# A change to a kernel

A Trainium2 kernel in raw Bass. Each change is traced through the code before it is run; then its result is given, and at the end why.

## The inputs

From the reference program:

~~~python
D_MODEL = 1024
BATCH = 1
SEQ = 256
DEPTH = 2
N_EVEN = (DEPTH + 1) // 2
N_ODD = DEPTH // 2
EPS = 1e-6
ATTN_WIDTH = D_MODEL // 2
CONV_WIDTH = D_MODEL // 2
DA_HEADS = 4
DA_HEAD_DIM = ATTN_WIDTH // (2 * DA_HEADS)
DA_V_DIM = 2 * DA_HEAD_DIM
Q_BLOCK = 128
CONV_KERNEL = 31
CONV_GROUPS = 8
AB_IN_WIDTH = 3 * ATTN_WIDTH + 2 * CONV_WIDTH
HGRN_HEADS = 8
HGRN_KDIM = D_MODEL // HGRN_HEADS
HGRN_VDIM = D_MODEL // HGRN_HEADS
HGRN_CHUNK = 32
HGRN_IN_WIDTH = 4 * D_MODEL
FFN_DENSE = 2816
N_EXPERTS = 8
TOP_K = 2
FFN_EXPERT = 3584
kernel_name = 'hybrid_diffattn_conformer_hgrn2_moe'
_drawn_inputs = setup_inputs
def setup_inputs(seed: int = 0) -> dict:
    key = jax.random.key(seed)
    ks = jax.random.split(key, 22)
    def normal(k, shape, scale):
        return jax.random.normal(k, shape, jnp.float32) * scale
    def gain(k, shape):
        return 1.0 + normal(k, shape, 0.02)
    return {
        'x': normal(ks[0], (BATCH, SEQ, D_MODEL), 1.0),
        'mix_norm': gain(ks[1], (DEPTH, D_MODEL)),
        'ffn_norm': gain(ks[2], (DEPTH, D_MODEL)),
        'ab_w_in': normal(ks[3], (N_EVEN, D_MODEL, AB_IN_WIDTH), D_MODEL ** -0.5),
        'ab_w_out': normal(ks[4], (N_EVEN, ATTN_WIDTH + CONV_WIDTH, D_MODEL), (ATTN_WIDTH + CONV_WIDTH) ** -0.5),
        'da_q_gain': gain(ks[5], (N_EVEN, DA_HEAD_DIM)),
        'da_k_gain': gain(ks[6], (N_EVEN, DA_HEAD_DIM)),
        'da_lambda': normal(ks[7], (N_EVEN, 4, DA_HEAD_DIM), 0.1),
        'da_subln': gain(ks[8], (N_EVEN, DA_V_DIM)),
        'conv_dw': normal(ks[9], (N_EVEN, CONV_KERNEL, CONV_WIDTH), CONV_KERNEL ** -0.5),
        'conv_dw_bias': normal(ks[10], (N_EVEN, CONV_WIDTH), 0.01),
        'conv_gn_gain': gain(ks[11], (N_EVEN, CONV_WIDTH)),
        'conv_gn_bias': normal(ks[12], (N_EVEN, CONV_WIDTH), 0.01),
        'hgrn_w_in': normal(ks[13], (N_ODD, D_MODEL, HGRN_IN_WIDTH), D_MODEL ** -0.5),
        'hgrn_lb_logits': normal(ks[14], (N_ODD, HGRN_HEADS * HGRN_KDIM), 0.5),
        'hgrn_norm': gain(ks[15], (N_ODD, D_MODEL)),
        'hgrn_w_out': normal(ks[16], (N_ODD, D_MODEL, D_MODEL), D_MODEL ** -0.5),
        'ffn_w_in': normal(ks[17], (N_EVEN, D_MODEL, 2 * FFN_DENSE), D_MODEL ** -0.5),
        'ffn_w_out': normal(ks[18], (N_EVEN, FFN_DENSE, D_MODEL), FFN_DENSE ** -0.5),
        'moe_router': normal(ks[19], (N_ODD, D_MODEL, N_EXPERTS), D_MODEL ** -0.5),
        'moe_w_in': normal(ks[20], (N_ODD, N_EXPERTS, D_MODEL, 2 * FFN_EXPERT), D_MODEL ** -0.5),
        'moe_w_out': normal(ks[21], (N_ODD, N_EXPERTS, FFN_EXPERT, D_MODEL), FFN_EXPERT ** -0.5),
    }
def setup_inputs(seed=0):
    import zlib
    import numpy as np
    out = dict(_drawn_inputs(seed))
    spreads = {}
    factors = {'da_k_gain': 9.224,
     'conv_dw_bias': 3.763,
     'conv_gn_gain': 13.393,
     'conv_gn_bias': 26.574,
     'hgrn_norm': 28.762,
     'da_subln': 6.353,
     'ffn_norm': 6.685}
    for name, (base, spread) in spreads.items():
        noise = np.random.default_rng([zlib.crc32(name.encode()), seed]).standard_normal(out[name].shape)
        drawn = base * np.exp(spread * noise) if base else spread * noise
        out[name] = __import__('jax').numpy.asarray(drawn.astype(out[name].dtype))
    for name, factor in factors.items():
        out[name] = (out[name] * factor).astype(out[name].dtype)
    return out
~~~

## The kernel

This version passes the check below. Parts that the changes do not touch are left out, as marked.

~~~python
import math
from contextlib import ExitStack
import concourse.bass as bass
from concourse import mybir
ALU = mybir.AluOpType
ACT = mybir.ActivationFunctionType
AX = mybir.AxisListType
F32 = mybir.dt.float32
F32R = mybir.dt.float32r
BF16 = mybir.dt.bfloat16
I8 = mybir.dt.int8
I32 = mybir.dt.int32
P = 128
T = 256
TT = T // P
D = 1024
KC = D // P
UC = 256
UNIT = KC * UC
OC = UNIT // D
R = 6
S = 3
POOL_FROM, POOL_TO = 3, 13
EPS = 1e-6
HEADS = 4
HD = 64
TAPS = 31
PE_TAPS = 6
# ... lines 29 to 34 left out
U_AB_OUT, N_OUT = 10, 4
U_FFN = 14
FFN_STEPS = 11
U_HG_IN, N_HG_IN = U_FFN + 3 * FFN_STEPS, 16
U_HG_OUT = U_HG_IN + N_HG_IN
U_MOE = U_HG_OUT + N_OUT
# ... lines 41 to 43 left out
HG_ORDER = [1024 + 256 * i for i in range(4)] + [256 * i for i in range(4)] \
    + [3072 + 256 * i for i in range(3)] + [2048 + 256 * i for i in range(4)] + [3072 + 256 * 3]
C_MIX, C_FFN, C_HN, C_LB, C_DWB, C_GG, C_GB, C_SUB, C_QG, C_KG = 0, 16, 32, 40, 48, 52, 56, 60, 61, 62
N_PAR = 63
# ... lines 48 to 53 stand in the diff
        def sb(name, shape, dt=F32):
            return ctx.enter_context(nc.sbuf_tensor(name, shape, dt))
        def sem(name):
            return ctx.enter_context(nc.semaphore(name))
        bank = ctx.enter_context(nc.psum_tensor("bank", [P, 8, 512], F32))
        raw = sb("raw", [P, R, UNIT])
        w_h = sb("w_h", [P, S, UNIT], F32R)
        w_l = sb("w_l", [P, S, UNIT], F32R)
        x = sb("x", [P, TT, D])
        xn = sb("xn", [P, TT, D])
        h_h = sb("h_h", [P, KC, T], F32R)
        h_l = sb("h_l", [P, KC, T], F32R)
        ident = sb("ident", [P, P])
        ones = sb("ones", [P, P])
        mean_all = sb("mean_all", [P, P])
        mean_64 = sb("mean_64", [P, P])
        before = sb("before", [P, P])
        slot_no = sb("slot_no", [P, 2, P])
        expert_no = sb("expert_no", [P, NE])
# ... lines 73 to 79 stand in the diff
        flag = sb("flag", [P, 1], I32)
        warm = sb("warm", [P, 16])
        ident_h = sb("ident_h", [P, P], BF16)
        span = sb("span", [P, 5, 2, P], F32R)
        lmask = sb("lmask", [P, 7, P], I8)
        def phase(items):
            made = []
            with ExitStack() as inner:
                for n, shape, dt in items:
                    made.append(inner.enter_context(nc.sbuf_tensor(n, shape, dt)))
            return made
        (par_rows, dw_rows, lam_rows, lam_prod, lam, ident_b, mask_b, conv_in, conv_y, sig, q_raw, sq, rs, q_t, k_t, v_n,
         p_0, p_1, w_t, smx, nmx, ssum, rsum) = phase([
            ("par_rows", [P, P], F32), ("dw_rows", [P, P], F32), ("lam_rows", [P, 4, HD], F32), ("lam_prod", [P, 2, HD], F32),
            ("lam", [P, 8], F32), ("ident_b", [P, P], BF16), ("mask_b", [P, P], BF16),
            ("conv_in", [P, 4, TAPS - 1 + T], F32), ("conv_y", [P, 4, T], F32),
            ("sig", [P, 512], F32), ("q_raw", [P, 4, 512], F32), ("sq", [P, 2, 512], F32), ("rs", [P, 2, 512], F32),
            ("q_t", [P, HEADS, T], F32), ("k_t", [P, HEADS, T], F32), ("v_n", [P, TT, 512], F32),
            ("p_0", [P, 2, HEADS, P], F32), ("p_1", [P, 2, HEADS, T], F32), ("w_t", [P, HEADS, 384], F32),
# ... lines 99 to 102 left out
        key_t, qry_t, val_n, lf_h, lf_l, att, dq, dk, decay, lb = phase([
            ("key_t", [P, HH, T], F32), ("qry_t", [P, HH, T], F32), ("val_n", [P, TT, D], F32),
            ("lf_h", [P, TT, D], F32R), ("lf_l", [P, TT, D], F32R), ("att", [P, HH, 3, P], F32),
            ("dq", [P, 2, 512], F32), ("dk", [P, 2, 512], F32), ("decay", [P, 2, 512], F32), ("lb", [P, 5, HH], F32)])
        (gain_row, x_g, x_b, logit_t, logit, pick, rank, comb, sel, scat, hs_h, hs_l, m_silu, m_act, ma_h, ma_l,
         y_h, y_l) = phase([
            ("gain_row", [P, D], F32), ("x_g", [P, TT, D], F32), ("x_b", [P, 3, TT, D], BF16), ("logit_t", [NE, T], F32),
# ... lines 110 to 112 left out
            ("sel", [P, 2, P], BF16), ("scat", [P, T], F32R),
            ("hs_h", [P, KC, P], F32R), ("hs_l", [P, KC, P], F32R), ("m_silu", [P, UC], F32), ("m_act", [P, UC], F32),
            ("ma_h", [P, 2, UC], F32R), ("ma_l", [P, 2, UC], F32R), ("y_h", [P, D], F32R), ("y_l", [P, D], F32R)])
        diag = w_t[:].rearrange("p h (a t) -> p (h a) t", t=P)
        gate_t = xn[:].rearrange("p a (b t) -> p (a b) t", t=T)
# ... lines 118 to 124 left out
        w_in = [sem(f"w_in{i}") for i in range(R)]
        w_high, w_used = sem("w_high"), sem("w_used")
        w_low, w_low_pool = sem("w_low"), sem("w_low_pool")
        x_in, par_in, lam_in, rout_in, gain_in = sem("x_in"), sem("par_in"), sem("lam_in"), sem("rout_in"), sem("gain_in")
# ... lines 129 to 135 stand in the diff
        qk_raw, qk_sq, qk_ms, qk_ln, qk_rs, q_n, v_cp = (sem(k) for k in "qk_raw qk_sq qk_ms qk_ln qk_rs q_n v_cp".split())
        s_sc, s_mx, s_nm, s_ex, s_rc, s_p0, s_w = (sem(k) for k in "s_sc s_mx s_nm s_ex s_rc s_p0 s_w".split())
        a_t, a_wt, a_o, a_sq, a_ms, a_ln, a_rs, a_of, a_h, a_l = (sem(f"a_{k}") for k in "t wt o sq ms ln rs of h l".split())
        g_m, g_c, g_sq, g_v, g_ln, g_rs, g_n, g_s, g_h, g_l = (sem(f"g_{k}") for k in "m c sq v ln rs n s h l".split())
        f_silu, f_mul, f_high, f_low = (sem(f"f_{k}") for k in "silu mul high low".split())
        hg_ev, hg_d, hg_ln, hg_t, hg_h, hg_l, hg_gg, hg_z = (sem(f"hg_{k}") for k in "ev d ln t h l gg z".split())
        hd, hd_cp, sp_d, sp_e, sp_m, sp_k, sp_s, sp_c0, sp_c1 = (sem(k) for k in "hd hd_cp sp_d sp_e sp_m sp_k sp_s sp_c0 sp_c1".split())
        o_o, o_sq, o_ms, o_ln, o_rs, o_n, o_g, o_h, o_l = (sem(f"o_{k}") for k in "o sq ms ln rs n g h l".split())
        r_high, r_low, r_lt, r_lc, r_lg, r_d, r_e, r_rank, r_flag = (sem(f"r_{k}") for k in "high low lt lc lg d e rank flag".split())
        x_gain, x_part = sem("x_gain"), sem("x_part")
        m_sel, m_gat, m_pt, m_scat, m_hh, m_hl = (sem(f"m_{k}") for k in "sel gat pt scat hh hl".split())
        m_si, m_mul, m_t, m_ah, m_al, m_yh, m_yl, m_sc, m_add = (sem(f"m_{k}") for k in "si mul t ah al yh yl sc add".split())
        stored = sem("stored")
        n_const = {}
        def in_cols(w):
            return w.rearrange("(c p) f -> p c f", p=P)
        def out_rows(w):
            return w.rearrange("(s c p) d -> s p c d", p=P, c=OC)
# ... lines 154 to 181 left out
        def split_high(act, u0, rounds=0):
            act.wait_ge(w_in[u0 % R], 16 * (u0 // R + 1) + 16 * rounds)
            if u0 >= S:
                act.wait_ge(w_used, u0 - S + 1 + R * rounds)
            act.activation(w_h[:, u0 % S, :], raw[:, u0 % R, :], ACT.Copy).then_inc(w_high, 1)
        def split_low(eng, u0, rounds=0):
            eng.wait_ge(w_high, u0 + 1 + R * rounds)
            eng.tensor_tensor(w_l[:, u0 % S, :], raw[:, u0 % R, :], w_h[:, u0 % S, :],
                              ALU.subtract).then_inc(w_low_pool if POOL_FROM <= u0 < POOL_TO else w_low, 1)
# ... lines 191 to 196 left out
        def _(pool):
            made = [0]
            def step(ins):
                made[0] += 1
                ins.then_inc(const, 1)
                pool.wait_ge(const, made[0])
            def select(view, pattern, base, cm, op=ALU.is_ge, fill=0.0):
                step(pool.affine_select(out=view, in_=view, compare_op=op, fill=fill, base=base, pattern=pattern,
# ... lines 205 to 210 stand in the diff
            with nc.allow_non_contiguous_dma(reason="small parameters, loaded once"):
                param_rows(pool, par_in_pool, (A["conv_dw_bias"], C_DWB), (A["conv_gn_gain"], C_GG), (A["conv_gn_bias"], C_GB))
                pool.dma_start(lam_rows[:], A["da_lambda"].rearrange("o a b -> o (a b)").to_broadcast([P, 4 * HD])).then_inc(lam_in, 16)
                pool.dma_start(router[:], A["moe_router"][0].rearrange("(c p) e -> p c e", p=P)).then_inc(rout_in, 16)
# ... lines 215 to 236 left out
            for u in range(POOL_FROM, POOL_TO):
                if u == POOL_TO - 1:
                    pool.wait_ge(par_cp, 2)
                    for c in range(2):
                        for k in range(PE_TAPS):
                            col = (TAPS - PE_TAPS + k) * 4 + 2 + c
                            pool.tensor_scalar(diag[:, c * PE_TAPS + k, :], ident[:], dw[:, col:col + 1], None, ALU.mult).then_inc(c_diag, 1)
# ... lines 244 to 261 left out
            def gate_gain(heads):
                for h in heads:
                    pool.tensor_scalar(gate_t[:, h, :], gate_t[:, h, :], par[:, C_HN + h:C_HN + h + 1], None,
                                       ALU.mult).then_inc(hg_gg, 1)
# ... lines 266 to 269 left out
            for g in range(GROUPS):
# ... lines 271 to 275 left out
                for li in range(2):
                    if 2 * p + li < 7:
                        h = LEVELS[2 * p + li]
                        ins = pool.tensor_tensor(half_of(level_of(dk, g, li), h, 0), half_of(k, h, 0),
                                                 half_of(level_of(decay, g, li), h, 0), ALU.mult)
                    elif tt == 0:
                        ins = pool.tensor_tensor(level_of(dk, g, li), k, level_of(decay, g, li), ALU.mult)
                ins.then_inc(sp_k, 1)
            pool.wait_ge(hg_ev, 20)
            gate_gain((HH - 2, HH - 1))
            pool.wait_ge(o_ms, 4)
# ... lines 287 to 293 stand in the diff
                    pool.wait_ge(x_part, 2 * part + tt + 1)
                    dst = x_g[:, tt, :] if part == 0 else x_b[:, 2, tt, :]
                    pool.tensor_tensor(dst, x_g[:, tt, :], x_b[:, part, tt, :], ALU.subtract).then_inc(x_gain, 1)
        @block.sync
        def _(sp):
            for tt in range(TT):
                sp.dma_start(x[:, tt, :], A["x"][0, tt * P:(tt + 1) * P, :]).then_inc(x_in, 16)
            sp.wait_ge(const, n_const["rows"])
            with nc.allow_non_contiguous_dma(reason="small parameters, loaded once"):
                sp.dma_start(dw_rows[0:TAPS * 4, :], A["conv_dw"].rearrange("o k (c p) -> (o k c) p", p=P)).then_inc(par_in, 16)
                param_rows(sp, par_in, (A["ffn_norm"], C_FFN), (A["hgrn_norm"], C_HN), (A["hgrn_lb_logits"], C_LB))
            for i in range(N_AB_IN):
                load(sp, U_AB_IN + i, as_in, ab_in[:, :, AB_ORDER[i]:AB_ORDER[i] + UC])
            for i in range(N_OUT):
                load(sp, U_AB_OUT + i, as_out, ab_out[i])
# ... lines 309 to 345 left out
            def moe_round(r):
                u = U_MOE + r * NE * MOE_UNITS
# ... lines 348 to 350 left out
            moe_a(U_MOE, 0, 0, 0)
            moe_b(U_MOE + 1, 0, 0, 0)
            moe_a(U_MOE + 2, 0, 1, 0)
# ... lines 354 to 359 left out
                sp.wait_ge(m_add, over * (4 * (NE + 1)) + (4 * NE + 3 + 2 * tt))
                sp.dma_start(out[0, tt * P:(tt + 1) * P, :], x[:, tt, :]).then_inc(stored, 16)
            sp.wait_ge(stored, 16 * TT)
# ... lines 363 to 372 stand in the diff
                    b = j if n == 3 else 4 + j
                    for c in range(2):
# ... lines 375 to 390 stand in the diff
            dve.wait_ge(par_t, 2)
            dve.tensor_copy(dw[:], bank[:, 1, 0:P]).then_inc(par_cp, 1)
            dve.wait_ge(par_cp, 2)
            dve.tensor_scalar(par[:, C_SUB:C_SUB + 1], par[:, C_SUB:C_SUB + 1], 1.0 - LAM_INIT, None, ALU.mult).then_inc(sub_g, 1)
            norm_low(0, C_MIX)
            split_low(dve, 1)
            split_low(dve, 2)
            dve.wait_ge(lam_in, 16)
            for i in range(2):
                dve.tensor_tensor(lam_prod[:, i, :], lam_rows[:, 2 * i, :], lam_rows[:, 2 * i + 1, :], ALU.mult).then_inc(lam_d, 1)
            dve.wait_ge(lam_d, 2)
            dve.tensor_reduce(lam[:, 0:2], lam_prod[:], AX.X, ALU.add).then_inc(lam_d, 1)
            def conv_value(i):
                dve.wait_ge(c_s, i + 1)
                dve.tensor_tensor(conv_in[:, 2 * i:2 * i + 2, TAPS - 1:], bank[:, 0, :].rearrange("p (a t) -> p a t", a=2),
                                  sig[:].rearrange("p (a t) -> p a t", a=2), ALU.mult).then_inc(c_g, 1)
            def conv_taps(i, first, end):
                if first == 0:
                    dve.wait_ge(c_g, i + 1)
                    for c in (2 * i, 2 * i + 1):
                        dve.tensor_scalar(conv_y[:, c, :], conv_in[:, c, 0:T], dw[:, c:c + 1], par[:, C_DWB + c:C_DWB + c + 1],
                                          ALU.mult, ALU.add).then_inc(c_y, 1)
                    first = 1
                with dve.Fori(first, end) as k:
                    for c in (0, 1):
                        ch = 2 * i + c
                        dve.wait_ge(c_y, k * 2 + (2 * TAPS * i + c - 1))
                        dve.scalar_tensor_tensor(out=conv_y[:, ch, :], in0=conv_in[:, ch, bass.ds(k, T)],
                                                 scalar=dw[:, bass.ds(k * 4 + ch, 1)], in1=conv_y[:, ch, :],
                                                 op0=ALU.mult, op1=ALU.add).then_inc(c_y, 1)
            def qk_norm(i):
                dst, col = (q_t, C_QG) if i < 2 else (k_t, C_KG)
                dve.wait_ge(qk_rs, i + 1)
                dve.scalar_tensor_tensor(out=dst[:, 2 * (i % 2):2 * (i % 2) + 2, :],
                                         in0=q_raw[:, i, :].rearrange("p (a t) -> p a t", a=2), scalar=par[:, col:col + 1],
                                         in1=rs[:, i % 2, :].rearrange("p (a t) -> p a t", a=2),
                                         op0=ALU.mult, op1=ALU.mult).then_inc(q_n, 1)
            dve.wait_ge(const, n_const["early"])
# ... lines 429 to 441 left out
            dve.tensor_scalar(lam[:, 5:6], lam[:, 4:5], -LAM_INIT, None, ALU.add).then_inc(lam_d, 1)
            def row_max(b):
# ... lines 444 to 448 left out
                dve.tensor_scalar(nmx[:, idx:idx + n], smx[:, idx:idx + n], -HD ** -0.5, None, ALU.mult).then_inc(s_nm, 1)
            def weights(qt, pr):
# ... lines 451 to 454 left out
                dve.tensor_scalar(rsum[:, 8 * qt + 4:8 * qt + 8], rsum[:, 8 * qt + 4:8 * qt + 8], lam[:, 5:6], None, ALU.mult).then_inc(s_rc, 1)
                dve.wait_ge(s_rc, 2 * qt + 2)
                for h in range(HEADS):
                    dve.wait_ge(s_p0, 4 * qt + h + 1)
                    dve.scalar_tensor_tensor(out=pr[:, 0, h, :], in0=pr[:, 1, h, :], scalar=rsum[:, 8 * qt + 4 + h:8 * qt + 5 + h],
                                             in1=pr[:, 0, h, :], op0=ALU.mult, op1=ALU.add).then_inc(s_w, 1)
# ... lines 461 to 473 left out
            dve.tensor_tensor(conv_y[:, 2:4, :], bank[:, 0, :].rearrange("p (a t) -> p a t", a=2), conv_y[:, 2:4, :],
                              ALU.add).then_inc(c_sum, 1)
# ... lines 476 to 478 left out
            for b in range(2):
                dve.wait_ge(a_rs, b + 1)
                dve.scalar_tensor_tensor(out=q_raw[:, b, :], in0=bank[:, 6 + b, :], scalar=par[:, C_SUB:C_SUB + 1], in1=rs[:, b, :],
                                         op0=ALU.mult, op1=ALU.mult).then_inc(a_of, 1)
# ... lines 483 to 490 left out
            for b in range(2):
                dve.wait_ge(g_rs, b + 1)
                v = conv_y[:, 2 * b:2 * b + 2, :]
                dve.tensor_tensor(v, v, rs[:, b, :].rearrange("p (a t) -> p a t", a=2), ALU.mult).then_inc(g_n, 1)
            for b in range(2):
                dve.wait_ge(g_h, b + 1)
                dve.tensor_tensor(h_l[:, 4 + 2 * b:6 + 2 * b, :], conv_y[:, 2 * b:2 * b + 2, :], h_h[:, 4 + 2 * b:6 + 2 * b, :],
# ... lines 498 to 509 stand in the diff
                if s0:
                    dve.wait_ge(f_low, j2 + s0)
                dve.tensor_tensor(act_f[:], silu_g[:], bank[:, 2 + par_s, :], ALU.mult).then_inc(f_mul, 1)
            def ffn_low(s0, j2, par_s):
                dve.wait_ge(f_high, j2 + (s0 + 1))
                dve.tensor_tensor(act_l[:, par_s, :], act_f[:], act_h[:, par_s, :], ALU.subtract).then_inc(f_low, 1)
            def ffn_step(s0, j, par_s, last=False):
# ... lines 517 to 524 stand in the diff
            with dve.Fori(0, 4) as j:
# ... lines 526 to 535 stand in the diff
            dve.wait_ge(lb_d, 3)
            dve.tensor_tensor(lb[:, 3, :], lb[:, 1, :], lb[:, 2, :], ALU.mult).then_inc(lb_d, 1)
            dve.wait_ge(lb_d, 4)
            dve.tensor_tensor(lb[:, 0, :], lb[:, 3, :], lb[:, 3, :], ALU.subtract).then_inc(lb_d, 1)
            dve.wait_ge(lb_d, 5)
            dve.tensor_scalar(lb[:, 4, :], lb[:, 0, :], -1.0, 1.0, ALU.mult, ALU.add).then_inc(lb_d, 1)
# ... lines 542 to 544 left out
            for i in range(N_HG_IN - 1):
                if i < 4:
                    dve.wait_ge(hg_ev, 2 * i + 2)
                    for h in (2 * i, 2 * i + 1):
                        dve.tensor_scalar(log_f[:, h, :], log_f[:, h, :], lb[:, 4, h:h + 1], lb[:, 0, h:h + 1],
                                          ALU.mult, ALU.add).then_inc(hg_z, 1)
                        dve.tensor_scalar(key_t[:, h, :], key_t[:, h, :], lb[:, 4, h:h + 1], None, ALU.mult).then_inc(hg_d, 1)
                    dve.wait_ge(hg_z, 2 * i + 4)
                    dve.tensor_scalar(log_f[:, 2 * i:2 * i + 2, :], log_f[:, 2 * i:2 * i + 2, :], 1.2e-38, None, ALU.max).then_inc(hg_d, 1)
                split_low(dve, U_HG_IN + i + 3)
                if i == 13:
                    for q in range(4):
                        tt, hq = q // 2, q % 2
                        dve.wait_ge(hg_h, q + 1)
                        v = slice(hq * 512, (hq + 1) * 512)
                        dve.tensor_tensor(lf_l[:, tt, v], bank[:, 2 + q, :], lf_h[:, tt, v], ALU.subtract).then_inc(hg_l, 1)
            for q in range(4):
                tt, hq = q // 2, q % 2
                dve.wait_ge(hd, q + 1)
                dve.tensor_tensor(att[:, 4 * hq:4 * hq + 4, 2 * tt, :], bank[:, 2 + q, :].rearrange("p (h t) -> p h t", h=4),
                                  ident[:].unsqueeze(1).to_broadcast([P, 4, P]), ALU.mult).then_inc(hd_cp, 1)
# ... lines 566 to 596 left out
            dve.wait_ge(const, n_const["all"])
# ... lines 598 to 611 left out
            for j in range(4):
                dve.wait_ge(o_rs, j + 1)
                dve.tensor_tensor(o_nrm(j), bank[:, O_BANK[j], :], o_inv(j), ALU.mult).then_inc(o_n, 1)
                if j >= 1:
                    hg_low(j - 1)
                if j == 3:
                    split_low(dve, U_HG_OUT + 2)
                    dve.wait_ge(hg_gg, HH)
                dve.wait_ge(o_n, j + 1)
# ... lines 621 to 632 stand in the diff
                ins.then_inc(r_d, 1)
                dve.wait_ge(r_d, done[0])
            def wide(v):
                return v.unsqueeze(2).to_broadcast([P, TT, NE])
            ordr = expert_no[:].unsqueeze(1).to_broadcast([P, TT, NE])
            dve.wait_ge(r_lt, 1)
            dve.tensor_copy(logit_t[:], bank[0:NE, 4, 0:T]).then_inc(r_lc, 1)
            dve.wait_ge(r_lg, 1)
            step(dve.tensor_copy(logit[:, 0, :, :], bank[:, 5, 0:TT * NE].rearrange("p (a e) -> p a e", a=TT)))
            for k in range(2):
# ... lines 643 to 645 left out
                step(dve.tensor_tensor(logit[:, 2, :, :], logit[:, 1, :, :], ordr, ALU.mult))
                step(dve.tensor_reduce(pick[:, 2 + k, :], logit[:, 2, :, :], AX.X, ALU.max))
                step(dve.tensor_tensor(sl, ordr, wide(pick[:, 2 + k, :]), ALU.is_equal))
                if k == 0:
                    step(dve.scalar_tensor_tensor(out=logit[:, 3, :, :], in0=sl, scalar=-3.0e38, in1=src, op0=ALU.mult, op1=ALU.add))
            step(dve.tensor_tensor(pick[:, 4, :], pick[:, 1, :], pick[:, 0, :], ALU.subtract))
            n_const["exp"] = done[0]
            step(dve.tensor_tensor(logit[:, 6, :, :], logit[:, 4, :, :], logit[:, 5, :, :], ALU.add))
            n_const["sel"] = done[0]
            dve.wait_ge(r_e, 1)
            step(dve.tensor_scalar(pick[:, 6, :], pick[:, 5, :], 1.0, None, ALU.add))
# ... lines 657 to 672 left out
            def residual_part(e, tt, n):
                for half in range(2):
                    dve.wait_ge(m_sc, n * 4 + (2 * tt + half + 1))
                    v = x[:, tt, half * 512:(half + 1) * 512]
                    dve.scalar_tensor_tensor(out=v, in0=bank[:, 5 + half, :], scalar=comb[:, bass.ds(e + tt * (NE + 1), 1)], in1=v,
                                             op0=ALU.mult, op1=ALU.add).then_inc(m_add, 1)
# ... lines 679 to 683 left out
            def moe_mul(g, b):
                dve.wait_ge(m_si, g + 1)
                dve.tensor_tensor(m_act[:], m_silu[:], bank[:, b, UC:2 * UC], ALU.mult).then_inc(m_mul, 1)
# ... lines 687 to 697 left out
            def moe_round(r):
# ... lines 699 to 712 left out
                with dve.Fori(0, NE) as e:
# ... lines 714 to 732 left out
                    split_low(dve, u + 42, q)
                    split_low(dve, u + 43, q)
# ... lines 735 to 738 left out
                    split_low(dve, u + 44, q)
# ... lines 740 to 746 left out
        def _(act):
            act.wait_ge(const, n_const["rows"])
            with nc.allow_non_contiguous_dma(reason="small parameters, loaded once"):
                param_rows(act, par_in, (A["mix_norm"], C_MIX), (A["da_subln"], C_SUB))
                for c in (0, 1):
                    act.dma_start(par_rows[C_QG:C_QG + 1, c * HD:(c + 1) * HD], A["da_q_gain"]).then_inc(par_in, 16)
                    act.dma_start(par_rows[C_KG:C_KG + 1, c * HD:(c + 1) * HD], A["da_k_gain"]).then_inc(par_in, 16)
            tables = [0]
# ... lines 755 to 774 stand in the diff
                for j in range(4):
                    act.wait_ge(n_t, 4 * n + j + 1)
                    b = j if n == 3 else 4 + j
                    for c in range(2):
                        act.activation(h_h[:, 2 * j + c, :], bank[:, b, c * T:(c + 1) * T], ACT.Copy,
                                       scale=par[:, col + 2 * j + c:col + 2 * j + c + 1]).then_inc(n_high, 1)
            def inv_rms(n, count, src, dst, ready, ln, rs_sem, before=None):
                for i in range(n, n + count):
                    act.wait_ge(ready, i + 1)
                    if before is not None and before(i):
                        act.wait_ge(*before(i))
                    act.activation(dst(i), src(i), ACT.Ln, bias=eps[:]).then_inc(ln, 1)
                for i in range(n, n + count):
# ... lines 788 to 796 stand in the diff
                inv_rms(i, 2, lambda i: bank[:, 6 + i % 2, :], lambda i: rs[:, i % 2, :], qk_ms, qk_ln, qk_rs,
                        lambda i: (q_n, i - 1) if i >= 2 else None)
            def values(u):
                act.activation(v_n[:, :, (u - 8) * UC:(u - 7) * UC], bank[:, u % 2, :].rearrange("p (a f) -> p a f", a=TT),
                               ACT.Copy).then_inc(v_cp, 1)
            for u in range(N_AB_IN - 1):
                act.wait_ge(w_used, u + 1)
                if u in (1, 3):
                    if u == 3:
                        act.wait_ge(c_g, 1)
                    act.activation(sig[:], bank[:, 1, :], ACT.Sigmoid).then_inc(c_s, 1)
                if 4 <= u < 8:
# ... lines 809 to 812 left out
                    act.activation(sq[:, i % 2, :], bank[:, u % 2, :], ACT.Square).then_inc(qk_sq, 1)
# ... lines 814 to 819 left out
            act.activation(lam[:, 2:4], lam[:, 0:2], ACT.Exp).then_inc(lam_e, 1)
            def numerators(b):
                act.wait_ge(s_nm, b + 1)
                n = 4 if b < 2 else 2
                for g in range(n):
# ... lines 825 to 828 left out
                    act.activation(dst, bank[:, 2 + b, g * w:(g + 1) * w], ACT.Exp, scale=HD ** -0.5,
                                   bias=nmx[:, idx:idx + 1], accum_out=ssum[:, idx:idx + 1]).then_inc(s_ex, 1)
            def scaled(qt, pr):
                act.wait_ge(s_rc, 2 * qt + 1)
                for h in range(HEADS):
                    act.activation(pr[:, 0, h, :], pr[:, 0, h, :], ACT.Copy,
                                   scale=rsum[:, 8 * qt + h:8 * qt + h + 1]).then_inc(s_p0, 1)
# ... lines 836 to 841 left out
            act.wait_ge(w_used, N_AB_IN)
# ... lines 843 to 849 left out
            for b in range(2):
                act.wait_ge(a_o, b + 1)
                act.activation(sq[:, b, :], bank[:, 6 + b, :], ACT.Square).then_inc(a_sq, 1)
            inv_rms(0, 2, lambda b: bank[:, b, :], lambda b: rs[:, b, :], a_ms, a_ln, a_rs, lambda b: (q_n, 4))
# ... lines 854 to 856 left out
            table(ACT.Ln)
            for b in range(2):
                act.wait_ge(g_c, b + 1)
                act.wait_ge(a_ms, b + 1)
                act.activation(sq[:, b, :].rearrange("p (a t) -> p a t", a=2), conv_y[:, 2 * b:2 * b + 2, :], ACT.Square).then_inc(g_sq, 1)
            inv_rms(0, 2, lambda b: bank[:, 2 + b, :], lambda b: rs[:, b, :], g_v, g_ln, g_rs, lambda b: (a_of, b + 1))
            table(ACT.Silu)
            for b in range(2):
                act.wait_ge(g_n, b + 1)
                for c in (2 * b, 2 * b + 1):
                    act.activation(conv_y[:, c, :], conv_y[:, c, :], ACT.Silu, scale=par[:, C_GG + c:C_GG + c + 1],
                                   bias=par[:, C_GB + c:C_GB + c + 1]).then_inc(g_s, 1)
                act.wait_ge(g_s, 2 * b + 2)
                act.activation(h_h[:, 4 + 2 * b:6 + 2 * b, :], conv_y[:, 2 * b:2 * b + 2, :], ACT.Copy).then_inc(g_h, 1)
            act.wait_ge(rout_in, 16)
            act.activation(router_h[:], router[:], ACT.Copy).then_inc(r_high, 1)
# ... lines 873 to 881 stand in the diff
                    act.wait_ge(f_mul, s0 + j2)
                act.activation(silu_g[:], bank[:, s_par, :], ACT.Silu).then_inc(f_silu, 1)
            def ffn_high(s0, j2, s_par):
                act.wait_ge(f_mul, s0 + j2 + 1)
                if s0 >= 2:
                    act.wait_ge(w_used, U_FFN + 3 * s0 - 1 + (j2 * 3))
# ... lines 888 to 904 left out
                    split_high(act, U_FFN + 11 + 3 * k, j)
            ffn_gate(10, 0, 0, U_FFN + 30)
            split_high(act, U_FFN + 33)
# ... lines 908 to 916 stand in the diff
                act.wait_ge(w_used, U_HG_IN + i + 1)
                src = bank[:, (U_HG_IN + i) % 2, :].rearrange("p (a t) -> p a t", a=2)
                c = 2 * (i % 4)
                if i < 4:
                    act.activation(log_f[:, c:c + 2, :], src, ACT.Sigmoid).then_inc(hg_ev, 1)
                    act.activation(key_t[:, c:c + 2, :], src, ACT.Sigmoid, scale=-1.0).then_inc(hg_ev, 1)
                elif i < 8:
                    act.activation(qry_t[:, c:c + 2, :], src, ACT.Silu).then_inc(hg_ev, 1)
                elif i < 11:
                    if i == 8:
                        act.wait_ge(n_t, 12)
# ... lines 928 to 930 left out
                split_high(act, U_HG_IN + i + 3)
                if i == 11:
                    for q in range(4):
                        act.wait_ge(hg_d, 3 * 4)
                        act.activation(log_f[:, 2 * q:2 * q + 2, :], log_f[:, 2 * q:2 * q + 2, :], ACT.Ln).then_inc(hg_ln, 1)
# ... lines 936 to 940 left out
            for g in range(GROUPS):
# ... lines 942 to 945 left out
                act.activation(decay[:, g % 2, :], bank[:, (0, 1, 6)[g % 3], :], ACT.Exp).then_inc(sp_e, 1)
            table(ACT.Ln)
            for j in range(4):
                act.wait_ge(o_o, j + 1)
                act.activation(o_sqs(j), bank[:, O_BANK[j], :], ACT.Square).then_inc(o_sq, 1)
            inv_rms(0, 4, lambda j: bank[:, 2 + j, :], o_inv, o_ms, o_ln, o_rs)
            table(ACT.Silu)
            act.wait_ge(w_used, U_HG_OUT)
            for j in range(4):
                if j == 3:
                    act.activation(gate_t[:, HH - 2:HH, :], bank[:, 2, :].rearrange("p (a t) -> p a t", a=2), ACT.Silu).then_inc(hg_ev, 1)
                    split_high(act, U_HG_OUT + 2)
                act.wait_ge(o_g, j + 1)
                act.activation(h_h[:, 2 * j:2 * j + 2, :], o_nrm(j).rearrange("p (a t) -> p a t", a=2), ACT.Copy).then_inc(o_h, 1)
# ... lines 960 to 967 stand in the diff
                    act.activation(x_b[:, part, tt, :], x_g[:, tt, :], ACT.Copy).then_inc(x_part, 1)
            act.wait_ge(r_d, n_const["exp"])
            act.activation(pick[:, 5, :], pick[:, 4, :], ACT.Exp).then_inc(r_e, 1)
# ... lines 971 to 974 left out
            def moe_gate(g, first, b_par, b_used):
                act.wait_ge(w_used, b_used)
                if not first:
# ... lines 978 to 988 left out
            def moe_round(r):
                u = U_MOE + r * NE * MOE_UNITS
# ... lines 991 to 994 left out
                with act.Fori(0, NE) as e:
# ... lines 996 to 998 left out
                    act.wait_ge(w_used, e * MOE_UNITS + (u + 2))
# ... lines 1000 to 1008 left out
                    act.activation(scat[:], bank[:, 7, 0:T], ACT.Copy).then_inc(m_scat, 1)
# ... lines 1010 to 1016 left out
                    act.wait_ge(w_used, e * MOE_UNITS + (u + 42))
# ... lines 1018 to 1026 left out
        def _(pe):
            def three(o, a_high, a_low, b_high, b_low, start, stop):
                pe.matmul(o, a_high, b_high, start=start, stop=False, skip_group_check=True)
                pe.matmul(o, a_high, b_low, start=False, stop=False, skip_group_check=True)
                return pe.matmul(o, a_low, b_high, start=False, stop=stop, skip_group_check=True)
            def keep_warm(n, b):
                for _ in range(n):
                    pe.matmul(bank[:, b, :].rearrange("p (a t) -> p a t", a=4), ident_h[:],
                              ident_h[:].unsqueeze(1).to_broadcast([P, 4, P]), start=True, stop=True)
            def unit_to_features(u0, b, rounds=0, norm=None):
                wait_split(pe, u0, rounds)
                wh, wl = as_in(w_h, u0 % S), as_in(w_l, u0 % S)
                for mch in range(2):
                    f = slice(mch * P, (mch + 1) * P)
                    for c in range(KC):
                        if norm is not None and mch == 0:
                            pe.wait_ge(n_low, KC * norm + c + 1)
                        last = three(bank[:, b, mch * T:(mch + 1) * T], wh[:, c, f], wl[:, c, f], h_h[:, c, :], h_l[:, c, :],
                                     c == 0, c == KC - 1)
                last.then_inc(w_used, 1)
            def unit_to_tokens(u0, b, midway=None):
                wait_split(pe, u0)
                wh, wl = as_in(w_h, u0 % S), as_in(w_l, u0 % S)
                for tt in range(TT):
                    if tt == 1 and midway is not None:
                        midway()
                    t = slice(tt * P, (tt + 1) * P)
                    for c in range(KC):
                        last = three(bank[:, b, tt * UC:(tt + 1) * UC], h_h[:, c, t], h_l[:, c, t], wh[:, c, :], wl[:, c, :],
                                     c == 0, c == KC - 1)
                last.then_inc(w_used, 1)
# ... lines 1058 to 1084 stand in the diff
            pe.wait_ge(par_in_pool, 16 * 3)
            pe.transpose(bank[:, 0, 0:P], par_rows[:], ident[:]).then_inc(par_t, 1)
            pe.transpose(bank[:, 1, 0:P], dw_rows[:], ident[:]).then_inc(par_t, 1)
            pe.wait_ge(par_cp, 2)
            free = {2: (c_g, 1), 3: (c_s, 1), 4: (c_g, 2), 5: (c_s, 2), 6: (qk_sq, 1), 7: (qk_sq, 2), 8: (qk_sq, 3), 9: (qk_sq, 4)}
            def qk_mean(i):
# ... lines 1091 to 1093 left out
                pe.matmul(bank[:, 6 + i % 2, :], mean_64[:], sq[:, i % 2, :], start=True, stop=True).then_inc(qk_ms, 1)
# ... lines 1095 to 1103 left out
            keep_warm(20, 1)
# ... lines 1105 to 1122 left out
            for c in range(2):
                for k in range(PE_TAPS):
                    first = TAPS - PE_TAPS + k
# ... lines 1126 to 1128 left out
            for h in range(HEADS):
# ... lines 1130 to 1132 left out
                pe.transpose(bank[:, 2 + h, 2 * P:3 * P], p_1[:, 0, h, P:2 * P], ident[:]).then_inc(a_t, 1)
# ... lines 1134 to 1149 left out
            for b in range(2):
                pe.wait_ge(a_sq, b + 1)
                pe.matmul(bank[:, b, :], mean_all[:], sq[:, b, :], start=True, stop=True).then_inc(a_ms, 1)
# ... lines 1153 to 1155 left out
            def variances():
                for b in range(2):
                    pe.wait_ge(g_sq, b + 1)
                    pe.matmul(bank[:, 2 + b, :], mean_64[:], sq[:, b, :], start=True, stop=True).then_inc(g_v, 1)
# ... lines 1160 to 1164 left out
            def ffn_out_unit(s0, j, b, first, last_unit, u0=None):
                pe.wait_ge(f_low, j * 2 + (s0 + 1))
                unit_out(U_FFN + 3 * s0 + 4 if u0 is None else u0, lambda c, tt: act_h[:, b, c * T + tt * P:c * T + (tt + 1) * P],
                         lambda c, tt: act_l[:, b, c * T + tt * P:c * T + (tt + 1) * P], first, last_unit, j)
            def ffn_body(s0, j, b):
                nb = 1 - b
                if s0:
                    pe.wait_ge(f_silu, j * 2 + s0)
                unit_to_features(U_FFN + 3 * s0 + 2, nb, j)
                if s0:
                    pe.wait_ge(f_mul, j * 2 + s0)
# ... lines 1176 to 1253 left out
            pe.wait_ge(const, n_const["all"])
# ... lines 1255 to 1277 left out
            for c in range(KC):
                pe.wait_ge(n_low, KC * 3 + c + 1)
# ... lines 1280 to 1287 left out
            pe.wait_ge(r_d, n_const["sel"])
            s0, s1 = logit[:, 6, 0, :], logit[:, 6, 1, :]
# ... lines 1290 to 1320 left out
            def moe_in(u0, b, half, rounds):
                wait_split(pe, u0, rounds)
                wh, wl = as_in(w_h, u0 % S), as_in(w_l, u0 % S)
# ... lines 1324 to 1326 left out
                last.then_inc(w_used, 1)
# ... lines 1328 to 1332 left out
            def moe_out(u0, g, b, first, last_unit, rounds, turn=None):
                pe.wait_ge(m_al, g + 1)
                wait_split(pe, u0, rounds)
                wh, wl = as_out(w_h, u0 % S), as_out(w_l, u0 % S)
# ... lines 1337 to 1344 left out
                last.then_inc(w_used, 1)
# ... lines 1346 to 1400 left out
~~~

## The check

Each version is built for the chip and then run in the instruction-level simulator with its race detector on. The run must end, and the outputs must be finite and agree with the reference within bounds. A version can fail by a data race, a semaphore race, a deadlock, NaN or inf, wrong values, a read of memory that it has not written, or a refusal by the build. The simulator fills memory that was never written with NaN and refuses most reads of bytes that still belong to an earlier tile.

## Change 1, to the kernel above

~~~diff
--- before.py
+++ after.py
@@ -48,6 +48,7 @@
 LEVELS = [1, 2, 4, 8, 16, 32, 64]
 PAIRS = 4
 O_BANK = (7, 6, 0, 1)
+WARM = (0, 6, 6, 6)
 GROUPS = PAIRS * (HH // 2) * TT
 def build(nc, A, out):
     with ExitStack() as ctx:
@@ -73,7 +74,8 @@
         par = sb("par", [P, P])
         dw = sb("dw", [P, P])
         eps = sb("eps", [P, 1])
-        n_stat = sb("n_stat", [P, 4, 3, TT])
+        n_stat = sb("n_stat", [P, 4, 5, TT])
+        rs_diag = sb("rs_diag", [P, TT, P])
         router = sb("router", [P, KC, NE])
         router_h = sb("router_h", [P, KC, NE], F32R)
         router_l = sb("router_l", [P, KC, NE], F32R)
@@ -129,7 +131,8 @@
         par_in_pool = sem("par_in_pool")
         par_t, par_cp = sem("par_t"), sem("par_cp")
         const, dve_const = sem("const"), sem("dve_const")
-        n_sq, n_ln, n_rs, n_xn, n_t, n_high, n_low = (sem(f"n_{k}") for k in "sq ln rs xn t high low".split())
+        n_sq, n_eps, n_ln, n_rs, n_diag, n_xn, n_t, n_high, n_low = (
+            sem(f"n_{k}") for k in "sq eps ln rs diag xn t high low".split())
         o_part, x_add = sem("o_part"), sem("x_add")
         lam_d, lam_e, sub_g, lb_d = sem("lam_d"), sem("lam_e"), sem("sub_g"), sem("lb_d")
         c_s, c_g, c_y, c_diag, c_pe, c_sum = (sem(k) for k in "c_s c_g c_y c_diag c_pe c_sum".split())
@@ -205,6 +208,7 @@
                                         channel_multiplier=cm))
             step(pool.memset(ident[:], 0.0))
             select(ident[:], [[-1, P]], 0, 1, ALU.not_equal, 1.0)
+            n_const["ident"] = made[0]
             step(pool.memset(par_rows[:], 0.0))
             step(pool.memset(dw_rows[:], 0.0))
             n_const["rows"] = made[0]
@@ -287,7 +291,7 @@
             pool.dma_start(gain_row[:], A["ffn_norm"][1:2, :].to_broadcast([P, D])).then_inc(gain_in, 16)
             pool.wait_ge(gain_in, 16)
             for tt in range(TT):
-                pool.wait_ge(n_xn, 2 * 3 + tt + 1)
+                pool.wait_ge(n_xn, tt + 1)
                 pool.tensor_tensor(x_g[:, tt, :], xn[:, tt, :], gain_row[:], ALU.mult).then_inc(x_gain, 1)
             for part in range(2):
                 for tt in range(TT):
@@ -363,10 +367,28 @@
         @block.vector
         def _(dve):
             dve.memset(eps[:], EPS).then_inc(dve_const, 1)
-            def norm_scale(n):
-                dve.wait_ge(n_rs, n + 1)
-                for tt in range(TT):
-                    dve.tensor_scalar(xn[:, tt, :], x[:, tt, :], n_stat[:, n, 2, tt:tt + 1], None, ALU.mult).then_inc(n_xn, 1)
+            def add_part(n, tt, half):
+                if tt + half < 2:
+                    dve.wait_ge(o_part, 3 * (n - 1) + 2 * tt + half + 1)
+                else:
+                    dve.wait_ge(w_used, (U_FFN, U_HG_IN, U_MOE)[n - 1])
+                v = x[:, tt, half * 512:(half + 1) * 512]
+                dve.tensor_tensor(v, bank[:, 4 + 2 * tt + half, :], v, ALU.add).then_inc(x_add, 1)
+            def norm_eps(n, tt):
+                dve.wait_ge(n_sq, 4 * n + 2 * tt + 1)
+                dve.tensor_scalar(n_stat[:, n, 2, tt:tt + 1], n_stat[:, n, 0, tt:tt + 1], 1.0 / D, EPS, ALU.mult, ALU.add).then_inc(n_eps, 1)
+            def norm_diag(n, tt):
+                dve.wait_ge(n_rs, TT * n + tt + 1)
+                dve.tensor_scalar(rs_diag[:, tt, :], ident[:], n_stat[:, n, 4, tt:tt + 1], None, ALU.mult).then_inc(n_diag, 1)
+            def residual_norm(n):
+                add_part(n, 0, 0)
+                add_part(n, 0, 1)
+                norm_eps(n, 0)
+                add_part(n, 1, 0)
+                norm_diag(n, 0)
+                add_part(n, 1, 1)
+                norm_eps(n, 1)
+                norm_diag(n, 1)
             def norm_low(n, col):
                 for j in range(4):
                     dve.wait_ge(n_high, 8 * n + 2 * j + 2)
@@ -375,16 +397,11 @@
                         dve.scalar_tensor_tensor(out=h_l[:, 2 * j + c, :], in0=bank[:, b, c * T:(c + 1) * T],
                                                  scalar=par[:, col + 2 * j + c:col + 2 * j + c + 1], in1=h_h[:, 2 * j + c, :],
                                                  op0=ALU.mult, op1=ALU.subtract).then_inc(n_low, 1)
-            def residual(units):
-                for tt in range(TT):
-                    if tt == 0:
-                        dve.wait_ge(o_part, {U_FFN: 1, U_HG_IN: 2, U_MOE: 3}[units])
-                    else:
-                        dve.wait_ge(w_used, units)
-                    for half in range(2):
-                        v = x[:, tt, half * 512:(half + 1) * 512]
-                        dve.tensor_tensor(v, bank[:, 4 + 2 * tt + half, :], v, ALU.add).then_inc(x_add, 1)
-            norm_scale(0)
+            dve.wait_ge(const, n_const["ident"])
+            for tt in range(TT):
+                norm_eps(0, tt)
+            for tt in range(TT):
+                norm_diag(0, tt)
             split_low(dve, 0)
             dve.wait_ge(par_t, 1)
             dve.tensor_copy(par[:], bank[:, 0, 0:P]).then_inc(par_cp, 1)
@@ -498,12 +515,12 @@
                                   ALU.subtract).then_inc(g_l, 1)
             dve.wait_ge(r_high, 1)
             dve.tensor_tensor(router_l[:], router[:], router_h[:], ALU.subtract).then_inc(r_low, 1)
-            for u in range(U_AB_OUT, U_FFN - 1):
+            for u in range(U_AB_OUT, U_FFN - 2):
                 split_low(dve, u + 3)
-            residual(U_FFN)
-            norm_scale(1)
+            residual_norm(1)
+            norm_low(1, C_FFN)
+            split_low(dve, U_FFN + 1)
             split_low(dve, U_FFN + 2)
-            norm_low(1, C_FFN)
             def ffn_mul(s0, j2, par_s, used):
                 dve.wait_ge(w_used, used)
                 dve.wait_ge(f_silu, j2 + (s0 + 1))
@@ -517,8 +534,8 @@
                 ffn_mul(s0, j * 2, par_s, j * 6 + (U_FFN + (3 * s0 + 1 if s0 else 2)))
                 split_low(dve, U_FFN + 3 * s0 + 3, j)
                 ffn_low(s0, j * 2, par_s)
-                split_low(dve, U_FFN + 3 * s0 + 4, j)
                 if not last:
+                    split_low(dve, U_FFN + 3 * s0 + 4, j)
                     split_low(dve, U_FFN + 3 * s0 + 5, j)
             ffn_step(0, 0, 0)
             ffn_step(1, 0, 1)
@@ -526,10 +543,10 @@
                 ffn_step(2, j, 0)
                 ffn_step(3, j, 1)
             ffn_step(10, 0, 0, True)
-            residual(U_HG_IN)
-            norm_scale(2)
+            residual_norm(2)
+            norm_low(2, C_MIX + 8)
+            split_low(dve, U_HG_IN + 1)
             split_low(dve, U_HG_IN + 2)
-            norm_low(2, C_MIX + 8)
             dve.tensor_tensor(lb[:, 0, :], par[:, C_LB:C_LB + HH], par[:, C_LB:C_LB + HH], ALU.subtract).then_inc(lb_d, 1)
             dve.wait_ge(lb_d, 2)
             dve.reciprocal(lb[:, 2, :], lb[:, 1, :]).then_inc(lb_d, 1)
@@ -621,12 +638,14 @@
                 v = o_nrm(j).rearrange("p (a t) -> p a t", a=2)
                 dve.tensor_tensor(v, v, gate_t[:, 2 * j:2 * j + 2, :], ALU.mult).then_inc(o_g, 1)
             hg_low(3)
-            for u in range(U_HG_OUT, U_MOE - 1):
+            for u in range(U_HG_OUT, U_MOE - 2):
                 split_low(dve, u + 3)
-            residual(U_MOE)
-            norm_scale(3)
+            residual_norm(3)
+            norm_low(3, C_FFN + 8)
+            for tt in range(TT):
+                dve.tensor_scalar(xn[:, tt, :], x[:, tt, :], n_stat[:, 3, 4, tt:tt + 1], None, ALU.mult).then_inc(n_xn, 1)
+            split_low(dve, U_MOE + 1)
             split_low(dve, U_MOE + 2)
-            norm_low(3, C_FFN + 8)
             done = [0]
             def step(ins):
                 done[0] += 1
@@ -755,20 +774,27 @@
             def table(func):
                 act.activation(warm[:, tables[0]:tables[0] + 1], eps[:], func)
                 tables[0] += 1
+            def log_exp_table():
+                act.preload_act_table_set("natural_log_exp_and_others")
             def norm_sums(n):
                 act.wait_ge(dve_const, 1)
-                table(ACT.Ln)
+                log_exp_table()
+                def rsqrt(tt):
+                    act.wait_ge(n_sq, 4 * n + 2 * tt + 2)
+                    act.wait_ge(n_eps, TT * n + tt + 1)
+                    act.activation(n_stat[:, n, 3, tt:tt + 1], n_stat[:, n, 1, tt:tt + 1], ACT.Ln, scale=1.0 / D,
+                                   bias=n_stat[:, n, 2, tt:tt + 1]).then_inc(n_ln, 1)
+                    act.wait_ge(n_ln, TT * n + tt + 1)
+                    act.activation(n_stat[:, n, 4, tt:tt + 1], n_stat[:, n, 3, tt:tt + 1], ACT.Exp, scale=-0.5).then_inc(n_rs, 1)
                 for tt in range(TT):
-                    if n == 0:
-                        act.wait_ge(x_in, 16 * TT)
-                    else:
-                        act.wait_ge(x_add, 4 * (n - 1) + 2 * (tt + 1))
-                        act.wait_ge(n_t, 4 * n)
-                    act.activation(xn[:, tt, :], x[:, tt, :], ACT.Square, accum_out=n_stat[:, n, 0, tt:tt + 1]).then_inc(n_sq, 1)
-                act.wait_ge(n_sq, TT * (n + 1))
-                act.activation(n_stat[:, n, 1, :], n_stat[:, n, 0, :], ACT.Ln, scale=1.0 / D, bias=eps[:]).then_inc(n_ln, 1)
-                act.wait_ge(n_ln, n + 1)
-                act.activation(n_stat[:, n, 2, :], n_stat[:, n, 1, :], ACT.Exp, scale=-0.5).then_inc(n_rs, 1)
+                    for half in range(2):
+                        if n == 0:
+                            act.wait_ge(x_in, 16 * TT)
+                        else:
+                            act.wait_ge(x_add, 4 * (n - 1) + 2 * tt + half + 1)
+                        v = slice(half * 512, (half + 1) * 512)
+                        act.activation(xn[:, tt, v], x[:, tt, v], ACT.Square, accum_out=n_stat[:, n, half, tt:tt + 1]).then_inc(n_sq, 1)
+                    rsqrt(tt)
             def norm_high(n, col):
                 if n == 0:
                     act.wait_ge(par_cp, 1)
@@ -788,9 +814,9 @@
                     act.wait_ge(ln, i + 1)
                     act.activation(dst(i), dst(i), ACT.Exp, scale=-0.5).then_inc(rs_sem, 1)
             norm_sums(0)
-            table(ACT.Sigmoid)
             split_high(act, 0)
             norm_high(0, C_MIX)
+            table(ACT.Sigmoid)
             split_high(act, 1)
             split_high(act, 2)
             def qk_inv(i):
@@ -873,9 +899,9 @@
             for u in range(U_AB_OUT, U_FFN - 1):
                 split_high(act, u + 3)
             norm_sums(1)
+            norm_high(1, C_FFN)
             table(ACT.Silu)
             split_high(act, U_FFN + 2)
-            norm_high(1, C_FFN)
             def ffn_gate(s0, j2, s_par, a_used):
                 act.wait_ge(w_used, a_used)
                 if not (isinstance(j2, int) and s0 + j2 == 0):
@@ -908,9 +934,9 @@
             ffn_high(10, 0, 0)
             split_high(act, U_FFN + 34)
             norm_sums(2)
+            norm_high(2, C_MIX + 8)
             table(ACT.Sigmoid)
             split_high(act, U_HG_IN + 2)
-            norm_high(2, C_MIX + 8)
             act.wait_ge(lb_d, 1)
             act.activation(lb[:, 1, :], lb[:, 0, :], ACT.Exp).then_inc(lb_d, 1)
             for i in range(N_HG_IN - 1):
@@ -960,8 +986,8 @@
             for u in range(U_HG_OUT, U_MOE - 1):
                 split_high(act, u + 3)
             norm_sums(3)
+            norm_high(3, C_FFN + 8)
             split_high(act, U_MOE + 2)
-            norm_high(3, C_FFN + 8)
             for part in range(2):
                 for tt in range(TT):
                     act.wait_ge(x_gain, 2 * part + tt + 1)
@@ -1058,27 +1084,37 @@
             def unit_out(u0, ah, al, first, last_unit, rounds=0, midway=None):
                 wait_split(pe, u0, rounds)
                 wh, wl = as_out(w_h, u0 % S), as_out(w_l, u0 % S)
-                for c in range(OC):
-                    if c == 1 and midway is not None:
-                        midway()
+                def part(c, tt, half):
+                    v = slice(half * 512, (half + 1) * 512)
+                    return three(bank[:, 4 + 2 * tt + half, :], ah(c, tt), al(c, tt), wh[:, c, v], wl[:, c, v],
+                                 first and c == 0, last_unit and c == OC - 1)
+                if last_unit:
                     for tt in range(TT):
                         for half in range(2):
-                            v = slice(half * 512, (half + 1) * 512)
-                            last = three(bank[:, 4 + 2 * tt + half, :], ah(c, tt), al(c, tt), wh[:, c, v], wl[:, c, v],
-                                         first and c == 0, last_unit and c == OC - 1)
-                        if last_unit and c == OC - 1 and tt == 0:
-                            last.then_inc(o_part, 1)
+                            for c in range(OC):
+                                last = part(c, tt, half)
+                            if tt + half < 2:
+                                last.then_inc(o_part, 1)
+                else:
+                    for c in range(OC):
+                        if c == 1 and midway is not None:
+                            midway()
+                        for tt in range(TT):
+                            for half in range(2):
+                                last = part(c, tt, half)
                 last.then_inc(w_used, 1)
             def norm_turn(n):
                 for tt in range(TT):
-                    pe.wait_ge(n_xn, TT * n + tt + 1)
+                    pe.wait_ge(n_diag, TT * n + tt + 1)
                     for j in range(4):
                         b = j if n == 3 else 4 + j
                         for c in range(2):
-                            last = pe.transpose(bank[:, b, c * T + tt * P:c * T + (tt + 1) * P],
-                                                xn[:, tt, (2 * j + c) * P:(2 * j + c + 1) * P], ident[:])
+                            last = pe.matmul(bank[:, b, c * T + tt * P:c * T + (tt + 1) * P],
+                                             x[:, tt, (2 * j + c) * P:(2 * j + c + 1) * P], rs_diag[:, tt, :], start=True, stop=True)
                         if tt == TT - 1:
                             last.then_inc(n_t, 1)
+                    if tt == 0:
+                        keep_warm(WARM[n], 4 if n == 3 else 3)
             pe.wait_ge(const, n_const["rows"])
             norm_turn(0)
             pe.wait_ge(par_in, 16 * 10)
~~~

### Trace

1. Diff, in order.
 - `WARM = (0, 6, 6, 6)` is added.
 - `n_stat` grows from 3 to 5 columns per norm, and `rs_diag` [P,2,128] F32 is new (1 KiB per partition).
 - Semaphores `n_eps` and `n_diag` are new. Pool records `n_const["ident"]`.
 - Pool's wait on `n_xn` goes from `2*3+tt+1` to `tt+1`.
 - DVE: `norm_scale` and `residual` become `add_part`, `norm_eps`, `norm_diag` and `residual_norm`.
 - DVE: `norm_low` moves ahead of some `split_low` calls, and `split_low(+4)` is guarded by `not last`. Before `norm_low(3)` runs `residual_norm(3)`; after it, `xn` is formed for n=3 only.
 - ACT: `norm_sums` squares in halves, with a per-tt `rsqrt` and a table preload. `norm_high` moves ahead of the table and `split_high`.
 - PE: `unit_out` gets a bank-major order for `last_unit`, with three `o_part` increments. `norm_turn` becomes a matmul of `x` with `rs_diag`, plus `keep_warm` after tt=0 (bank 3, or bank 4 for n=3).

2. Arithmetic of the norm. Is the matmul the same function? The stationary operand is `x[:, tt, f-block]` (K=tokens, M=features) and the moving one is diag(rs). Then out[f,t] = x[t,f]·rs[t], as wanted. The Ln is taken over `scale=1/D` times the second half-sum, with bias first half-sum/D + EPS. That is ln(mean + EPS), and Exp at -0.5 follows. The values hold. Both operands are F32 in SBUF and the output is F32 in PSUM, 128 columns, inside one bank.

3. First-use order for n=0. DVE reads `ident` in `norm_diag`; `dve.wait_ge(const, n_const["ident"])` stands before it, and Pool's `step` makes the count ordered. `EPS` in `norm_eps` is an immediate. `norm_eps(0,tt)` waits `n_sq` ≥ 1, 3. ACT gives 1, 2 for tt=0, and the Ln there waits `n_sq` ≥ 2 and `n_eps` ≥ 1. ACT then squares tt=1, giving 3 and 4. DVE produces `n_eps` 1, 2 and then the diags, waiting `n_rs` ≥ 1, 2. There is no cycle. PE reads `x` only after `n_diag`, which depends on `n_rs`, `n_sq` and so on `x_in` ≥ 32.

4. Counts for n=1. `x_add` is 0 before it. The adds give 1, 2, 3, 4, and ACT waits `4*0+2*tt+half+1` = 1, 2, 3, 4. `n_sq` goes 5..8; `norm_eps` waits 5 and 7; Ln waits 6 and 8. `n_eps` is waited at 3, 4 and `n_rs` at 3, 4. For n=3 the last values are `x_add` 12, `n_sq` 16 and `n_rs` 8. All are reachable in DVE's order: add, add, eps 0, add, diag 0, add, eps 1, diag 1.

5. `o_part`. In the last unit PE finishes (0,0), (0,1), (1,0) with increments, and (1,1) through `w_used`. The waits are `3*(n-1)+2*tt+half+1` = 1, 2, 3 for n=1 and 7, 8, 9 for n=3, and for the fourth `w_used` ≥ U_FFN for n=1 and U_MOE for n=3. The counts match. DVE reads bank 4 while PE writes bank 5, and so on, so the banks differ at that point. For each bank the first contribution still comes first when `first` holds. Whether any call gives `midway` together with `last_unit` is in omitted lines and is not judged.

6. `norm_turn(1)` against the adds. Which banks does it write? `b = j if n == 3 else 4 + j`, so n=1 and n=2 write banks 4, 5, 6 and 7 on both tt trips. The tt=0 trip waits only `n_diag` ≥ 2n+1, which is 3 for n=1. It writes columns 0..127 and 256..383 of all four banks. Banks 4 to 7 hold the residual sums read by `add_part`: `bank[:, 4 + 2 * tt + half, :]`.

7. Which adds precede that increment? In `residual_norm` these are (0,0), (0,1) and (1,0), reading banks 4, 5 and 6. `norm_diag(n, 0)` then raises `n_diag` to 3. Only after it comes `add_part(n, 1, 1)`, which reads all 512 columns of bank 7. On PE, j=0..2 write banks 4, 5, 6, and j=3 writes bank 7. PE has no printed wait on `x_add` between `n_diag` ≥ 3 and that write.

8. Could something else order the pair? `add_part(n,1,1)` waits `w_used` ≥ U_FFN for n=1, which orders it behind the old accumulation, not ahead of the transposing matmul. The removed PE wait was `n_xn`; its increments came after `residual` had done all four adds, so it covered bank 7. The new wait covers only three banks. The call sites of `norm_turn(1)` and `norm_turn(2)` are left out. They are unchanged, and under the old code `n_xn` already made such a wait needless. `keep_warm` comes after the tt=0 matmuls, so it gives no ordering.

9. Effect. PE can overwrite bank 7 with the scaled transpose while DVE reads the residual there. The Trainium skill's PSUM page states that a TensorE write and a VectorE read of one bank and quadrant at once is a collision and that nothing arbitrates it. Here even the byte ranges overlap. Six small matmuls precede PE's write and the add may be finished by then, but nothing makes it so.

10. Norm 3. Output goes to banks 0..3 while the adds read 4..7, so this race does not arise. `keep_warm(6, 4)` writes bank 4 after `n_diag` ≥ 7, hence after the add of bank 4.

11. `rs_diag` reuse. DVE rewrites it for n=1 after earlier `norm_low(0)`, which waits `n_high`, raised after `n_t` reached 4; PE's reads for n=0 are over. Ordered.

12. `xn`. PE no longer reads it, so dropping `n_t` from the Square is sound. The n=3 write of `xn` by DVE follows `n_rs`, which follows the ACT squares. Pool waits `n_xn` ≥ 1, 2, and only n=3 increments it.

13. Split order. The last step's `split_low` of U_FFN+34 (48 = U_HG_IN+1) moves to after `norm_low(2)`. The sequence of units on `w_low` is kept: 47, 48, 49. Unit 47 is split before the norm, so PE can start on it. The same holds for U_FFN and U_MOE. No cycle shows.

14. Weighing. The bank 7 overlap at n=1, and again at n=2, is an unordered pair present on every schedule, so a race detector is expected to report it at the first residual norm. Space, counts and operand rules raise nothing earlier. The remaining doubt is a PE wait hidden in omitted call sites and the unseen preload call. The forecast is a data race on PSUM bank 7.

Verdict before the run: it fails with a data race (chance of passing: 6 in 100).

### Result

The version failed with a data race.

~~~text
PsumBankConflict: PSUM bank conflict (core 0): PE WRITE(bank) and the earlier DVE READ(bank) both use PSUM bank 7, partitions 0-31, and nothing orders them: the earlier instruction is DVE instruction #186 and engine PE is only synchronized with DVE instructions through #185.
Prior Instruction I-1532 : DVE TensorTensor wait:S[w_used]>=14 out=[dt.float32@x_set+1536:[[2048, 128], [1, 512]]] in=[dt.float32@bank_set+3584:[[4096, 128], [1, 512]], dt.float32@x_set+1536:[[2048, 128], [1, 512]]] op=AluOpType.add  update:S[x_add]++1
Current Instruction I-4548 :  PE Matmult out=[dt.float32@bank_set+3584:[[4096, 128], [1, 128]]] in=[dt.float32@rs_diag_set:[[256, 128], [1, 128]], dt.float32@x_set+768:[[2048, 128], [1, 128]]] start_tensor_calc=True stop_tensor_calc=True tile_size=(128, 128) tile_position=(0, 0) 
~~~

## Trying a fix

Steps 6 to 9 found it. DVE #186, the reader of `bank_set+3584` and `x_set+1536`, is `add_part(1, 1, 1)`; I-4548, reading `x_set+768`, is j=3, c=0. PE knows DVE through #185, its `n_diag`. PE needs `x_add` ≥ 4n there, also for n=2.

~~~diff
--- before.py
+++ after.py
@@ -1108,4 +1108,6 @@
                     pe.wait_ge(n_diag, TT * n + tt + 1)
                     for j in range(4):
+                        if n in (1, 2) and tt == 0 and j == 3:
+                            pe.wait_ge(x_add, 4 * n)
                         b = j if n == 3 else 4 + j
                         for c in range(2):
~~~

Four adds per residual norm make `x_add` 4 for n=1 and 8 for n=2, so the new wait covers the bank 7 read. That add needs only earlier PE work and `norm_diag(n, 0)`, so no cycle arises; the next increment follows later `o_part` work. Norm 3 writes banks 0 to 3 and needs no wait. A hidden conflict of the warm-up matmuls or the preload in unprinted lines is the main remaining risk. Chance of passing: 85 in 100.

The patched version passed the check.

The pass confirms that the wait on `x_add` before the j=3 matmuls orders the pair for n=1 and n=2; the patched version was not run on a chip. The patch cures the fault. It gives up only the freedom of those bank 7 matmuls, and of PE's work after them, to run before the fourth add; on the first trip banks 4 to 6 keep the start ahead of the fourth add that the change gave them.

## Why change 1 failed

The Trainium skill's PSUM page gives the deciding rule: a TensorE write and a VectorE read of one bank and quadrant need ordering. Before the change PE waited for `n_xn`, whose increments came from `norm_scale`, issued after all four adds. A chip would be exposed to `PSUM_COLLISION` or to an overwritten residual; how often the accesses would overlap was not measured.

The trace in hindsight. Steps 6 to 8 decided it: the first-trip wait on `n_diag`, the three adds ahead of it, and bank 7 left over.

Step 8 leaned on the omitted call sites of `norm_turn`; the result shows that no wait hidden there ordered the first pair. The failing run stopped at n=1, so it did not show the same pair at n=2, though the code is the same. The pass of the patched version, which keeps the preload call, the `o_part` counts and the moved splits, settles for the checker the doubt of step 5 and the doubt of step 14 about the preload call.

To carry over. When a late wait is replaced by a semaphore raised earlier in the producer's stream, list the producer instructions that now fall after the new increment. Check whether any of them, with nothing else to order it, conflicts with what the waiting engine does next: an access to the same bytes where one of the two writes, or in PSUM any access to the same bank and quadrant, even at other bytes.
